# A change to a kernel

A Trainium2 kernel in raw Bass. Each change is traced through the code before it is run; then its result is given, and at the end why.

## The inputs

From the reference program:

~~~python
D_MODEL = 1024
BATCH = 1
SEQ = 256
DEPTH = 1
SSM_WIDTH = D_MODEL
SSM_GROUP = 16
SSM_GROUPS = SSM_WIDTH // SSM_GROUP
SSM_STATE = 64
SSM_CHUNK = 128
DT_MIN = 1e-3
DT_MAX = 1e-1
HEAD_DIM = 64
HEADS_PER_GROUP = D_MODEL // 128
DILATED_GROUPS = ((128, 1), (512, 4), (2048, 16))
N_DIL = len(DILATED_GROUPS)
ATTN_WIDTH = HEADS_PER_GROUP * HEAD_DIM
QKV_WIDTH = N_DIL * ATTN_WIDTH
ROPE_DIM = HEAD_DIM // 4
ROPE_THETA = 500000.0
Q_BLOCK = 128
NEG_INF = -1e30
EPS = 1e-6
SPLITS = (SSM_WIDTH, SSM_WIDTH, QKV_WIDTH, QKV_WIDTH, QKV_WIDTH, ATTN_WIDTH, D_MODEL, D_MODEL)
IN_WIDTH = sum(SPLITS)
HG_HEADS = 4
HG_DK = 128
HG_DV = 128
HG_WIDTH = HG_HEADS * HG_DK
HG_CHUNK = 64
DA_HEADS = 4
DA_HEAD = 64
DA_VDIM = 2 * DA_HEAD
DA_QK_WIDTH = DA_HEADS * 2 * DA_HEAD
DA_WIDTH = DA_HEADS * DA_VDIM
ROPE_THETA_2 = 10000.0
N_GROUPS = 4
EXPERTS_PER_GROUP = 8
N_EXPERTS = N_GROUPS * EXPERTS_PER_GROUP
TOP_K = 2
D_FF_EXPERT = 512
MOE_BLOCK = 128
def setup_inputs(seed=0):
    out = dict(first_inputs(seed))
    for name, value in second_inputs(seed + 1).items():
        if name != "x":
            out[name + "_2"] = value
    return out
def setup_inputs(seed=0):
    import zlib
    import numpy as np
    out = dict(_drawn_inputs(seed))
    spreads = {}
    factors = {'norm_w': 3.113,
     'lam_re': 200.0,
     'lam_im': 2.731,
     'b_re': 2.885,
     'b_im': 4.164,
     'c_im': 2.961,
     'q_norm_w': 3.795,
     'k_norm_w': 4.434,
     'hg_out_norm_2': 28.88,
     'da_k_norm_2': 15.481,
     'da_out_norm_2': 107.351,
     'b_router_group_2': 29.112,
     'b_router_expert_2': 31.856,
     'norm_mix_2': 2.956,
     'da_q_norm_2': 4.734,
     'norm_moe_2': 7.776}
    for name, (base, spread) in spreads.items():
        noise = np.random.default_rng([zlib.crc32(name.encode()), seed]).standard_normal(out[name].shape)
        drawn = base * np.exp(spread * noise) if base else spread * noise
        out[name] = __import__('jax').numpy.asarray(drawn.astype(out[name].dtype))
    for name, factor in factors.items():
        out[name] = (out[name] * factor).astype(out[name].dtype)
    return out
~~~

## The kernel

This version passes the check below. Parts that the changes do not touch are left out, as marked.

~~~python
import math
from contextlib import ExitStack
import numpy as np
import concourse.bass as bass
from concourse import mybir
F32 = mybir.dt.float32
I32 = mybir.dt.int32
ALU = mybir.AluOpType
ACT = mybir.ActivationFunctionType
AX = mybir.AxisListType
P = 128
T = 256
D = 1024
KD = D // P
TT = T // P
# ... lines 16 to 19 left out
HALF_PI = math.pi / 2
# ... lines 21 to 25 left out
ATT_TOKENS = np.arange(T).reshape(P, 2).T
# ... lines 27 to 33 left out
def constants():
# ... lines 35 to 40 left out
    for i in range(2):
        t, s = ATT_TOKENS[i][:, None], ATT_TOKENS.reshape(1, T)
# ... lines 43 to 65 left out
        self.sem, self.made = sem, 0
# ... lines 67 to 70 left out
def link(eng, ins, sig):
    eng.wait_ge(sig.sem, mark(ins, sig))
# ... lines 73 to 86 left out
    def after_read(self, eng, s):
        eng.wait_ge(self.free[s % self.n], s // self.n + 1)
# ... lines 89 to 104 left out
STEPS = 18
# ... lines 106 to 124 left out
def qk_columns(inputs):
    gains = np.concatenate([inputs["q_norm_w"][0], inputs["k_norm_w"][0]])
    gains = np.concatenate([np.ones((6, 16), np.float32), gains[:, 16:]], 1)
    return np.concatenate([gains, gains], 1).T
def column_layout(inputs):
    return np.concatenate([inputs[name][0].reshape(KD, P).T for name in ("norm_w", "d_skip")], 1)
# ... lines 131 to 161 left out
def build(nc, A, out):
    stack = ExitStack()
    with stack:
# ... lines 165 to 173 left out
        hT = sb("hT", [P, KD, T])
        con = sb("con", [P, NCONST])
        small = sb("small", [P, 1024])
        psum = stack.enter_context(nc.psum_tensor("psum", [P, 8, 512], F32))
        banks = [psum[:, i, :] for i in range(8)]
# ... lines 179 to 184 left out
        def carve(start, sizes):
            got, at = [], start
            for n in sizes:
                got.append(area[:, at:at + n])
                at += n
            assert at <= 18944, at
# ... lines 191 to 232 left out
        work = mem[:, 4 * UNIT:6 * UNIT]
        phase = work[:, 0:1024].rearrange("p (b n) -> p b n", b=2)
        sin_t = work[:, 1024:2048].rearrange("p (b n) -> p b n", b=2)
        cos_t = work[:, 2048:3072].rearrange("p (b n) -> p b n", b=2)
        tmp_a, tmp_b = work[:, 3584:4096], work[:, 4096:4608]
        rot_re, rot_im = work[:, 4608:5120], work[:, 5120:5632]
        scan_re = work[:, 5632:6656].rearrange("p (b n) -> p b n", b=2)
        scan_im = work[:, 6656:7680].rearrange("p (b n) -> p b n", b=2)
        pool_tmp = work[:, 7680:8192]
        uT_, BTr_, BTi_, CTr_, CTi_, fa_, fb_, Hr_, Hi_, ptmp2, qT_, kT_, v_ = carve(
            0, [2048, 1024, 1024, 1024, 1024, 512, 512, 1024, 1024, 512, 3072, 3072, 3072])
        uT = uT_.rearrange("p (j t) -> p j t", j=8)
        BTr, BTi = (b.rearrange("p (j s) -> p j s", j=8) for b in (BTr_, BTi_))
        CTr, CTi = (b.rearrange("p (j s) -> p j s", j=8) for b in (CTr_, CTi_))
        fa, fb = (b.rearrange("p (t n) -> p t n", t=32) for b in (fa_, fb_))
        Hr, Hi = (b.rearrange("p (b n) -> p b n", b=2) for b in (Hr_, Hi_))
        qT, kT = (b.rearrange("p (g h t) -> p g h t", g=3, h=4) for b in (qT_, kT_))
        v_tok = v_.rearrange("p (i g n) -> p i g n", i=2, g=3)
        c_raw = [kT_[:, 0:1024], kT_[:, 1024:2048]]
        c_tmp = [qT_[:, 0:1024], qT_[:, 1024:2048]]
        setup_tmp = v_[:, 0:512].rearrange("p (t n) -> p t n", t=32)
        prm = v_[:, 512:512 + 20 * 32].rearrange("p (a t) -> p a t", a=20)
        (LR, LI, DT, LRDT, LIDT, RN, SN, AB, CS, ABR, ABI, DEN, RDEN, NR, T1, T2, T3, T4, FRE, NFIM) = range(20)
        stag = [xres[:, :, :].rearrange("p i n -> p (i n)")[:, 0:1024], xres[:, :, :].rearrange("p i n -> p (i n)")[:, 1024:2048],
                xn[:, :, :].rearrange("p i n -> p (i n)")[:, 0:1024]]
        sq_tmp = xn[:, 1, :]
        normw = small[:, 0:8]
        dskip = small[:, 8:16]
        ss = small[:, 16:18]
        rstd = small[:, 18:20]
        pst = small[:, 20:148].rearrange("p (a t) -> p a t", a=4)
# ... lines 264 to 270 stand in the diff
        ropang = small[:, 534:550].rearrange("p (i n) -> p i n", i=2)
        roprn = small[:, 550:566].rearrange("p (i n) -> p i n", i=2)
        ropsin = small[:, 566:582].rearrange("p (i n) -> p i n", i=2)
        ropcos = small[:, 582:598].rearrange("p (i n) -> p i n", i=2)
        hss = [small[:, 972 + 16 * n:988 + 16 * n] for n in range(3)]
        hrs = [small[:, 646 + 16 * n:662 + 16 * n] for n in range(3)]
        small_diag = v_[:, 2048:2304]
        ropt = small[:, 700:956].rearrange("p (n m) -> p n m", n=2)
        mx = small[:, 640:642]
        sm = small[:, 642:644]
        rs = small[:, 644:646]
        pj = Banks([banks[0], banks[1]], [sem("pj0_full"), sem("pj1_full")], [sem("pj0_free"), sem("pj1_free")])
        tp = Banks([banks[2], banks[3]], [sem("tp0_full"), sem("tp1_full")], [sem("tp0_free"), sem("tp1_free")])
        PJ_U, PJ_QKV, PJ_ATT, PJ_GLU, PJ_ZA, PJ_SO, PJ_AO, PJ_WO, PJ_END1 = (
            0, 8, 34, 50, 58, 62, 66, 70, 74)
        TP_X, TP_QK, TP_ATT, TP_M, TP_END1 = 0, 1, 13, 29, 33
        def att_fill(a):
            return PJ_ATT + min(2 * a + 2, 15)
        def zs_fill(m):
            return PJ_ATT + max(2 * m - 1, 0)
        for name, s in ([(f"u{n}", PJ_U + 4 * n + 3) for n in range(2)]
                        + [(name, PJ_QKV + dense_at(name) + 1) for name in DENSE]
                        + [(f"zs{n}", zs_fill(4 * n + 3)) for n in range(2)]
                        + [(f"glu{n}", PJ_GLU + 4 * n + 3) for n in range(2)]
                        + [(f"so{n}", PJ_SO + 2 * n + 1) for n in range(2)]
                        + [("za", PJ_ZA + 3)]
                        + [("ao", PJ_AO + 3)] + [(f"wo{n}", PJ_WO + 2 * n + 1) for n in range(2)]):
            last_fill[name] = s
        con_in, con2_in, x_in, xT_in, par_in, misc_in, bt_in, ct_in, xre_in, cols_in = (sem(s) for s in (
            "con_in", "con2_in", "x_in", "xT_in", "par_in", "misc_in", "bt_in", "ct_in", "xre_in", "cols_in"))
        act1, dve1, pool1 = Signal(sem("act_step1")), Signal(sem("dve_step1")), Signal(sem("pool_step1"))
        sq_done, var_done, diag_ready, hT_ready = sem("sq_done"), sem("var_done"), sem("diag_ready"), sem("hT_ready")
        dt_ready, decay_in, decay_ready = sem("dt_ready"), sem("decay_in"), sem("decay_ready")
        prm_ready, c_step, c_scaled = sem("prm_ready"), Signal(sem("c_step")), sem("c_scaled")
        phase_ready, trig_ready = Signal(sem("phase_ready")), Signal(sem("trig_ready"))
        bu_full, bu_free = sem("bu_full"), Signal(sem("bu_free"))
        scan_done, state_ready, y_part = Signal(sem("scan_done")), Signal(sem("state_ready")), sem("y_part")
        y_free = Signal(sem("y_free"))
        sq_ready = sem("sq_ready")
        rope_in, rope_ready = sem("rope_in"), sem("rope_ready")
        hrs_ready, qk_ready, tables_ready = sem("hrs_ready"), Signal(sem("qk_ready")), sem("tables_ready")
        y_all = sem("y_all")
        lb2 = small[:, 8:16].rearrange("p (r h) -> p r h", r=2)
        hgain = small[:, 28:156]
        dgain = small[:, 156:284].rearrange("p (c n) -> p c n", c=2)
        ogain = small[:, 284:412]
        lamv = small[:, 412:668].rearrange("p (r n) -> p r n", r=4)
        par2_in = sem("par2_in")
        mixw = small[:, 956:964]
        ssq2, ss2, rstd2 = small[:, 964:968].rearrange("p (c i) -> p c i", c=2), small[:, 968:970], small[:, 970:972]
        mixw_in, sq2_done, ss2_ready, root2_ready = (sem(s) for s in ("mixw_in", "sq2_done", "ss2_ready", "root2_ready"))
        xT2_full, diag2_ready, rows2_full, rows2_ready, hT2_ready = (sem(s) for s in (
            "xT2_full", "diag2_ready", "rows2_full", "rows2_ready", "hT2_ready"))
        diag2, rows2, square2 = work[:, 0:256], work[:, 256:512], work[:, 512:2560]
        PAIRS = 16
        p_sb = [work[:, 1024 * n:1024 * n + 1024].rearrange("p (w n) -> p w n", w=2) for n in range(2)]
        pT = [work[:, 2048 + 1024 * n:3072 + 1024 * n].rearrange("p (w n) -> p w n", w=2) for n in range(2)]
        oT = work[:, 4608:5632].rearrange("p (j t) -> p j t", j=4)
        gate_a = work[:, 5632:6656].rearrange("p (j t) -> p j t", j=4)
        gs_, m_, oaT_, mT_ = carve(2048, [2048, 2048, 1024, 2048])
        ths_, tha_ = ring[:, 3, 0:2048], ring[:, 3, 2048:4096]
        zs2_ = mT_
        gs, mT, zs2 = (b.rearrange("p (j t) -> p j t", j=8) for b in (gs_, mT_, zs2_))
# ... lines 334 to 340 stand in the diff
        s_full, s_free, m_ready, p_ready = sem("s_full"), Signal(sem("s_free")), Signal(sem("m_ready")), sem("p_ready")
        pn_ready = sem("pn_ready")
        gel_in, gel_th, g_ready = sem("gel_in"), sem("gel_th"), sem("g_ready")
        zt_ready, glu_used = sem("zt_ready"), sem("glu_used")
        th_za, oa_ready, m_done, x1_done = sem("th_za"), sem("oa_ready"), sem("m_done"), Signal(sem("x1_done"))
        th_s_ready, th_a_ready = sem("th_s_ready"), sem("th_a_ready")
        ATT_STEPS = HEADS
        def heads_and_tile(a):
            return a // 2, a % 2
        def att_fills(a):
            return range(TP_ATT + 2 * a, TP_ATT + 2 * a + 2)
        scope = ExitStack()
        block = scope.enter_context(nc.Block())
        @block.sync
        def _(sp):
            sp.dma_start(con[:, 0:NCONST1], A["constants"][:, 0:NCONST1]).then_inc(con_in, 16)
            sp.dma_start(xres[:, :, :], A["x"][0].rearrange("(i p) n -> p i n", p=P)).then_inc(x_in, 16)
            sp.dma_start(small[:, 0:16], A["columns"]).then_inc(cols_in, 16)
            sp.dma_start(hT[:, :, :], A["xT"]).then_inc(xT_in, 16)
            sp.dma_start(prm[:, 0:3, :].rearrange("p a t -> p (a t)"), A["ssm_par"]).then_inc(par_in, 16)
            load_unit(sp, 0)
            for n, dst in enumerate((BTr_, BTi_)):
                sp.dma_start(dst, A["ssm_b"][n]).then_inc(bt_in, 16)
            load_unit(sp, 1)
            for n in range(2):
                sp.dma_start(c_raw[n], A["ssm_c"][n]).then_inc(ct_in, 16)
            sp.dma_start(con[:, NCONST1:], A["constants"][:, NCONST1:]).then_inc(con2_in, 16)
            for n in range(2, 2 + len(DENSE) + 2):
                load_unit(sp, n)
            sp.wait_ge(qk_ready.sem, 6)
            for s in range(2):
                tp.after_read(sp, TP_QK + 10 + s)
# ... lines 373 to 376 left out
        def _(pool):
            for c, name in enumerate(("q_norm_w", "k_norm_w")):
                pool.dma_start(qkw[:, 3 * c:3 * c + 3, :], A[name][0, :, 0:16].partition_broadcast(P)).then_inc(misc_in, 16)
            pool.dma_start(qk_col, A["qk_columns"]).then_inc(misc_in, 16)
# ... lines 381 to 393 left out
            for pr in range(PAIRS):
# ... lines 395 to 403 left out
                link(pool, pool.tensor_tensor(Hi[:, b], Hi[:, b], ptmp2, ALU.add), state_ready)
            pool.wait_ge(y_free.sem, 8)
# ... lines 406 to 416 left out
        def _(act):
# ... lines 418 to 420 left out
            act.activation(xn[:, 0, :], xres[:, 0, :], ACT.Square, accum_out=ss[:, 0:1])
            act.activation(xn[:, 1, :], xres[:, 1, :], ACT.Square, accum_out=ss[:, 1:2]).then_inc(sq_done, 1)
            act.wait_ge(sq_done, 1)
            act.activation(rstd, ss, ACT.Sqrt, scale=1.0 / D, bias=eps).then_inc(var_done, 1)
            act.wait_ge(par_in, 16)
            act.activation(prm[:, DT, :], prm[:, DT, :], ACT.Exp).then_inc(dt_ready, 1)
            act.wait_ge(decay_in, 1)
            act.activation(mag_c, prm[:, LRDT, :], ACT.Exp)
            act.activation(prm[:, SN, :], frac_c, ACT.Sin, scale=TURN)
            link(act, act.activation(prm[:, AB, :], frac_c, ACT.Abs), act1)
            act.activation(prm[:, CS, :], prm[:, AB, :], ACT.Sin, scale=-TURN, bias=halfpi).then_inc(decay_ready, 1)
            def take_u(j):
                pj.to_read(act, PJ_U + j)
                pj.emptied(act.activation(uT[:, j, :], pj.tile(j)[:, 0:256], ACT.Copy), PJ_U + j)
            def trig(pr):
                b = pr % 2
                act.wait_ge(phase_ready.sem, pr + 1)
                if pr >= 2:
                    act.wait_ge(state_ready.sem, pr - 1)
                mark(act.activation(sin_t[:, b], phase[:, b], ACT.Abs, bias=quarter_off), act1)
                link(act, act.activation(cos_t[:, b], phase[:, b], ACT.Abs), act1)
                mark(act.activation(sin_t[:, b], sin_t[:, b], ACT.Abs, bias=half_off), act1)
                link(act, act.activation(cos_t[:, b], cos_t[:, b], ACT.Abs, bias=half_off), act1)
                act.activation(sin_t[:, b], sin_t[:, b], ACT.Sin, scale=TURN, bias=halfpi_off)
                link(act, act.activation(cos_t[:, b], cos_t[:, b], ACT.Sin, scale=TURN, bias=halfpi_off), trig_ready)
            for j in range(4):
                take_u(j)
            trig(0)
            for j in range(4, 6):
                take_u(j)
            trig(1)
            for j in range(6, 8):
                take_u(j)
            act.wait_ge(rope_in, 1)
            act.activation(ropsin, ropang, ACT.Sin)
            link(act, act.activation(roprn, ropang, ACT.Abs), act1)
# ... lines 457 to 463 stand in the diff
                    name, i = DENSE[d // 2], d % 2
                    s = PJ_QKV + d
                    pj.to_read(act, s)
                    c = int(name[-1])
                    if name[:-1] in "qk":
                        u = 3 * "qk".index(name[:-1]) + c
                        if u >= 3:
                            for q in range(2):
                                tp.to_read(act, TP_QK + 2 * (u - 3) + q)
                        dst = stag[u % 3][:, 512 * i:512 * i + 512]
                    elif name[:-1] == "v":
                        dst = v_tok[:, i, c, :]
                    else:
                        dst = (th_s if name[:-1] == "rs" else th_a)[:, i, 512 * c:512 * c + 512]
                    pj.emptied(act.activation(dst, pj.tile(s)[:, :], ACT.Copy), s)
                    if name[:-1] in "qk":
                        pj.after_read(act, s)
                        for n in range(8 * i, 8 * i + 8):
                            ins = act.activation(sq_tmp[:, 64 * n:64 * n + 64], stag[u % 3][:, 64 * n:64 * n + 64], ACT.Square,
                                                 accum_out=hss[u % 3][:, n:n + 1])
                        if i == 1:
                            ins.then_inc(sq_ready, 1)
                            act.wait_ge(sq_ready, u + 1)
                            act.activation(hrs[u % 3], hss[u % 3], ACT.Sqrt, scale=1.0 / HD, bias=eps).then_inc(hrs_ready, 1)
                if h >= 5 and h % 2 == 1 and (h - 5) // 2 < 6:
                    w = (h - 5) // 2
                    dst = (qT, kT)[w // 3][:, w % 3]
                    for q in range(2):
                        s = TP_QK + 2 * w + q
# ... lines 493 to 507 stand in the diff
                act.activation(zt[a % 2], pj.tile(zs_fill(a))[:, 0:256], ACT.Tanh, scale=0.5).then_inc(zt_ready, 1)
                if a >= 2:
                    pj.to_read(act, att_fill(a - 2))
                for w, s in enumerate(att_fills(a)):
                    tp.to_read(act, s)
                    tp.emptied(act.activation(pT[a % 2][:, w], tp.tile(s)[:, :], ACT.Copy), s)
            for s in range(2):
                pj.after_read(act, PJ_QKV + 24 + s)
            for i in range(2):
                act.activation(th_s[:, i, :], th_s[:, i, :], ACT.Tanh, scale=0.5).then_inc(th_s_ready, 1)
            for m in range(8):
                s = PJ_GLU + m
                pj.to_read(act, s)
                if m >= 2:
                    act.wait_ge(glu_used, m - 1)
                else:
                    pj.after_read(act, zs_fill(6 + m))
                pj.emptied(act.activation(zt[m % 2], pj.tile(s)[:, 0:256], ACT.Tanh, scale=0.25), s)
            for j in range(4):
                s = PJ_ZA + j
                pj.to_read(act, s)
                act.activation(gate_a[:, j, :], pj.tile(s)[:, 0:256], ACT.Tanh, scale=0.5).then_inc(th_za, 1)
            for i in range(2):
                act.activation(th_a[:, i, :], th_a[:, i, :], ACT.Tanh, scale=0.5).then_inc(th_a_ready, 1)
            act.wait_ge(glu_used, 8)
            for s in range(TP_M, TP_M + 4):
                tp.to_read(act, s)
                n = s - TP_M
                tp.emptied(act.activation(mT_[:, 512 * n:512 * n + 512], tp.tile(s)[:, :], ACT.Copy, scale=1.0 / 16), s)
            act.activation(rstd2, eps.to_broadcast([P, 2]), ACT.Sqrt)
            for n in range(4):
                i, c = n % 2, n // 2
                pj.after_read(act, PJ_WO + n)
                ins = act.activation(square2[:, 512 * n:512 * n + 512], xres[:, i, 512 * c:512 * c + 512], ACT.Square, accum_out=ssq2[:, c, i:i + 1])
                ins.then_inc(sq2_done, 1)
            act.wait_ge(ss2_ready, 1)
            act.activation(rstd2, ss2, ACT.Sqrt, scale=1.0 / D, bias=eps).then_inc(root2_ready, 1)
# ... lines 545 to 547 left out
        def _(pe):
            pe.wait_ge(con_in, 16)
            pe.wait_ge(diag_ready, 1)
            pe.matmul(tp.tile(TP_X)[:, 0:256], C("ones"), small_diag, start=True, stop=True).then_inc(tp.full[TP_X % 2], 1)
            def project_u(n, m):
                w = unit_ready(pe, f"u{n}")
                s = PJ_U + 4 * n + m
                pj.to_fill(pe, s)
                for k in range(KD):
                    if s == 0:
                        pe.wait_ge(hT_ready, k + 1)
                    ins = pe.matmul(pj.tile(s)[:, 0:256], w[:, k, P * m:P * m + P], hT[:, k, :], start=(k == 0), stop=(k == KD - 1))
                pj.filled(ins, s)
            def inputs_of_pair(pr):
                if pr >= 1:
                    pe.wait_ge(bu_free.sem, pr)
                j = pr // 2
                for w in range(2):
                    q = 2 * (pr % 2) + w
                    r = slice(32 * q, 32 * q + 32)
                    for n, BT in enumerate((BTr, BTi)):
                        ins = pe.matmul(banks[4 + w][:, 256 * n:256 * n + 256], BT[r, j, :], uT[r, j, :], start=True, stop=True)
                ins.then_inc(bu_full, 1)
            def outputs_of_pair(pr):
                pe.wait_ge(state_ready.sem, pr + 1)
                j = pr // 2
                if pr % 2 == 0 and j >= 2:
                    pe.wait_ge(y_free.sem, j - 1)
                for w in range(2):
                    q = 2 * (pr % 2) + w
                    dst = banks[6 + j % 2][32 * q:32 * q + 32, 0:256]
                    b, c = pr % 2, slice(256 * w, 256 * w + 256)
# ... lines 580 to 585 stand in the diff
            pj.after_read(pe, PJ_U)
            inputs_of_pair(0)
            for m in range(4):
                project_u(1, m)
                if m == 1:
                    inputs_of_pair(1)
            for s in range(2):
                pj.after_read(pe, PJ_U + 6 + s)
            pe.wait_ge(c_scaled, 1)
# ... lines 595 to 607 stand in the diff
                    pe.wait_ge(qk_ready.sem, w + 1)
                    for q in range(2):
                        s = TP_QK + 2 * w + q
                        tp.to_fill(pe, s)
                        for hp in range(2):
                            for i2 in range(2):
# ... lines 614 to 633 stand in the diff
                    tp.to_fill(pe, s)
                    for c in range(4):
                        ins = pe.transpose(tp.tile(s)[:, P * c:P * c + P], p_sb[a % 2][:, w, P * c:P * c + P], ident)
                    tp.filled(ins, s)
            def weigh_values(a):
                for s in att_fills(a):
                    tp.after_read(pe, s)
                j, i = heads_and_tile(a)
                s = att_fill(a)
                pj.to_fill(pe, s)
                for c, (tile, g) in enumerate(((0, 0), (1, 0), (i, 1), (i, 2))):
                    for w in range(2):
                        h = 2 * j + w
                        ins = pe.matmul(pj.tile(s)[64 * w:64 * w + 64, 0:P], v_tok[:, tile, g, 64 * h:64 * h + 64],
                                        pT[a % 2][:, w, P * c:P * c + P], start=(c == 0), stop=(c == 3), tile_position=(0, 64 * w))
# ... lines 649 to 656 stand in the diff
                w = unit_ready(pe, f"zs{a // 4}")
                pj.to_fill(pe, zs_fill(a))
                pj.filled(project_t(pe, w, a % 4, pj.tile(zs_fill(a))[:, 0:256], hT), zs_fill(a))
                if a >= 1:
                    weigh_values(a - 1)
                turn_p(a)
            weigh_values(ATT_STEPS - 1)
            def project_all(names, first, lhs):
                for n, name in enumerate(names):
                    w = unit_ready(pe, name)
                    for i in range(2):
                        s = first + 2 * n + i
                        pj.to_fill(pe, s)
                        pj.filled(project(pe, w, i, pj.tile(s)[:, :], lhs), s)
            pe.wait_ge(g_ready, 2)
            for m in range(8):
                w = unit_ready(pe, f"glu{m // 4}")
                pj.to_fill(pe, PJ_GLU + m)
                pj.filled(project_t(pe, w, m % 4, pj.tile(PJ_GLU + m)[:, 0:256], uT), PJ_GLU + m)
            w = unit_ready(pe, "za")
            for j in range(4):
                pj.to_fill(pe, PJ_ZA + j)
                pj.filled(project_t(pe, w, j, pj.tile(PJ_ZA + j)[:, 0:256], hT), PJ_ZA + j)
            pe.wait_ge(glu_used, 8)
            project_all(["so0", "so1"], PJ_SO, gs)
            pe.wait_ge(oa_ready, 4)
            w = unit_ready(pe, "ao")
            for n in range(4):
                s = PJ_AO + n
                pj.to_fill(pe, s)
# ... lines 687 to 701 left out
            for n in range(4):
# ... lines 703 to 706 left out
                if n == 2:
                    pe.wait_ge(s_free.sem, ATT_STEPS)
# ... lines 709 to 720 left out
        def _(dve):
# ... lines 722 to 736 left out
            link(dve, dve.scalar_tensor_tensor(out=R(LIDT), in0=R(LI), scalar=1.0 / (2 * math.pi), in1=R(DT), op0=ALU.mult, op1=ALU.mult), dve1)
# ... lines 738 to 770 left out
            def rope_angles():
# ... lines 772 to 775 left out
                link(dve, dve.tensor_scalar(roprn, ropang, 1.0 / (2 * math.pi), None, ALU.mult), dve1)
                link(dve, dve.tensor_scalar(roprn, roprn, ROUND, ROUND, ALU.add, ALU.subtract), dve1)
                c1 = 6.28125
                c2 = float(np.float32(np.round((2 * math.pi - c1) * 2 ** 20) / 2 ** 20))
                c3 = 2 * math.pi - c1 - c2
# ... lines 781 to 794 left out
            def rotate_and_scan(pr):
                b = pr % 2
                if pr + 1 < PAIRS:
# ... lines 798 to 808 left out
                link(dve, dve.tensor_tensor(two(tmp_b), two(sin_t[:, b]), bur, ALU.mult), bu_free)
                rotated = mark(dve.tensor_tensor(rot_im, tmp_a, tmp_b, ALU.subtract), dve1)
                if pr >= 2:
                    dve.wait_ge(state_ready.sem, pr - 1)
                for part, (dst, src) in enumerate(((scan_re, rot_re), (scan_im, rot_im))):
                    if part:
                        after(rotated)
                    for w in range(2):
                        c = slice(256 * w, 256 * w + 256)
# ... lines 818 to 820 left out
            def skip(j):
                dve.wait_ge(y_part, 2 * j + 2)
                link(dve, dve.scalar_tensor_tensor(out=uT[:, j, :], in0=uT[:, j, :], scalar=dskip[:, j:j + 1],
                                                   in1=banks[6 + j % 2][:, 0:256], op0=ALU.mult, op1=ALU.add), y_free)
            def norm_rope(w):
                x4 = stag[w % 3].rearrange("p (i h n) -> p i h n", i=2, h=8)
                x3 = stag[w % 3].rearrange("p (h n) -> p h n", h=16)
                dve.wait_ge(hrs_ready, w + 1)
                link(dve, dve.reciprocal(hrs[w % 3], hrs[w % 3]), dve1)
                link(dve, dve.tensor_tensor(x3, x3, bc(hrs[w % 3].unsqueeze(2), [P, 16, 64]), ALU.mult), dve1)
                t0, t1 = (ropt[:, n, :].rearrange("p (i h n) -> p i h n", i=2, h=8) for n in range(2))
                cos1, sin2, cos2, sin1 = (bc(rope_by_gain[:, a, w].unsqueeze(2), [P, 2, 8, 8]) for a in range(4))
                x1, x2 = x4[:, :, :, 0:8], x4[:, :, :, 8:16]
                t2, t3 = (a.rearrange("p (i h n) -> p i h n", i=2, h=8) for a in rope_tmp)
                mark(dve.tensor_tensor(t0, x1, cos1, ALU.mult), dve1)
                mark(dve.tensor_tensor(t1, x2, sin2, ALU.mult), dve1)
                mark(dve.tensor_tensor(t2, x2, cos2, ALU.mult), dve1)
                link(dve, dve.tensor_tensor(t3, x1, sin1, ALU.mult), dve1)
                mark(dve.tensor_tensor(x1, t0, t1, ALU.subtract), dve1)
                link(dve, dve.tensor_tensor(x2, t2, t3, ALU.add), qk_ready)
            angle_sums(0)
            decay_factors()
            rope_angles()
            for pr in range(PAIRS):
                rotate_and_scan(pr)
                if pr == 3:
                    dve.wait_ge(rope_ready, 1)
                    dve.wait_ge(con2_in, 16)
                    for a, (turn, half) in enumerate(((ropcos, 0), (ropsin, 1), (ropcos, 1), (ropsin, 0))):
                        ins = dve.tensor_tensor(rope_by_gain[:, a], bc(turn.unsqueeze(1), [P, 6, 2, 8]),
                                                bc(qkw[:, :, 8 * half:8 * half + 8].unsqueeze(2), [P, 6, 2, 8]), ALU.mult)
                    ins.then_inc(tables_ready, 1)
                    dve.wait_ge(tables_ready, 1)
                    for s in range(2):
                        pj.after_read(dve, PJ_U + 6 + s)
                if pr >= 3 and pr % 2 == 1 and (pr - 3) // 2 < 6:
# ... lines 857 to 863 stand in the diff
                if a >= 2:
                    for s in att_fills(a - 2):
                        tp.to_read(dve, s)
                link(dve, dve.scalar_tensor_tensor(out=p_sb[a % 2], in0=psum[:, 4 + 2 * (a % 2):6 + 2 * (a % 2), :], scalar=ATT_SCALE,
                                                   in1=bc(C(f"mask{i}").unsqueeze(1), [P, 2, 512]), op0=ALU.mult, op1=ALU.add), s_free)
                top = nmax[:, 2 * a:2 * a + 2]
                link(dve, dve.tensor_reduce(top, p_sb[a % 2], AX.X, ALU.max), dve1)
                link(dve, dve.tensor_scalar(top, top, -1.0, None, ALU.mult), m_ready)
            def norm_rows(a):
                dve.wait_ge(p_ready, a + 1)
                link(dve, dve.reciprocal(rrec[:, 2 * a:2 * a + 2], rsum[:, 2 * a:2 * a + 2]), dve1)
                for w in range(2):
                    n = 2 * a + w
                    ins = dve.tensor_scalar(p_sb[a % 2][:, w], p_sb[a % 2][:, w], rrec[:, n:n + 1], None, ALU.mult)
                ins.then_inc(pn_ready, 1)
            def take_output(a):
                j, i = heads_and_tile(a)
# ... lines 881 to 894 stand in the diff
                    mask_and_max(a + 1)
                s = zs_fill(a)
                dve.wait_ge(zt_ready, a + 1)
                pj.emptied(dve.scalar_tensor_tensor(out=zs2[:, a, :], in0=zt[a % 2], scalar=1.0, in1=pj.tile(s)[:, 0:256],
                                                    op0=ALU.add, op1=ALU.mult), s)
                if a >= 1:
                    take_output(a - 1)
            take_output(ATT_STEPS - 1)
            for n in range(2):
                y = uT_[:, 1024 * n:1024 * n + 1024]
                dve.wait_ge(gel_th, n + 1)
                dve.scalar_tensor_tensor(out=y, in0=gel[1 + n], scalar=1.0, in1=y, op0=ALU.add, op1=ALU.mult).then_inc(g_ready, 1)
            dve.wait_ge(g_ready, 2)
            for m in range(8):
                s = PJ_GLU + m
                if m < 2:
                    pj.after_read(dve, zs_fill(6 + m))
                pj.after_read(dve, s)
                link(dve, dve.scalar_tensor_tensor(out=gs[:, m, :], in0=zt[m % 2], scalar=1.0, in1=uT[:, m, :], op0=ALU.add,
                                                   op1=ALU.mult), dve1)
                dve.tensor_tensor(gs[:, m, :], gs[:, m, :], zs2[:, m, :], ALU.mult).then_inc(glu_used, 1)
            for j in range(4):
                s = PJ_ZA + j
                dve.wait_ge(th_za, j + 1)
                pj.emptied(dve.scalar_tensor_tensor(out=gate_a[:, j, :], in0=gate_a[:, j, :], scalar=1.0, in1=pj.tile(s)[:, 0:256],
                                                    op0=ALU.add, op1=ALU.mult), s)
                pj.after_read(dve, s)
                dve.tensor_tensor(oaT[:, j, :], oT[:, j, :], gate_a[:, j, :], ALU.mult).then_inc(oa_ready, 1)
            for n in range(4):
                s = PJ_SO + n
                i, c = n % 2, slice(512 * (n // 2), 512 * (n // 2) + 512)
# ... lines 926 to 929 left out
            for n in range(4):
                s = PJ_AO + n
                i, c = n % 2, slice(512 * (n // 2), 512 * (n // 2) + 512)
# ... lines 933 to 941 left out
            for n in range(4):
                s = PJ_WO + n
                i, c = n % 2, slice(512 * (n // 2), 512 * (n // 2) + 512)
# ... lines 945 to 1060 left out
        def _(act):
            act.wait_ge(lbe_in, 1)
            act.activation(lb2, lb2, ACT.Exp).then_inc(lbe_ready, 1)
            act.wait_ge(lam_in, 1)
            act.activation(lsum, lsum, ACT.Exp).then_inc(lam_ready, 1)
# ... lines 1066 to 1079 left out
            act.activation(e1_, d_, ACT.Exp)
            act.activation(e2_, d_, ACT.Exp, scale=-1.0)
            act.activation(e3_, k_end_diff, ACT.Exp, scale=-1.0)
            act.activation(eend, by_chunk(b_)[:, :, 63], ACT.Exp)
            act.activation(e4_, b_, ACT.Exp).then_inc(exp_ready, 1)
            for i in range(2):
                evacuate(dstag[1][:, 512 * i:512 * i + 512], PJ_DK + i)
            def head_sqrt(n):
                act.wait_ge(dss_ready, n + 1)
                act.activation(drs, dss, ACT.Sqrt, scale=1.0 / 64, bias=eps).then_inc(drs_ready, 1)
            def evacuate_turned(dst, first, n, scale=1.0):
                for s in range(first, first + n):
                    tp.to_read(act, s)
                    at = 512 * (s - first)
                    tp.emptied(act.activation(dst[:, at:at + 512], tp.tile(s)[:, :], ACT.Copy, scale=scale), s)
# ... lines 1095 to 1102 left out
            for i in range(2):
                pj.to_read(act, PJ_HOG + i)
                act.activation(og[:, i, :], pj.tile(PJ_HOG + i)[:, :], ACT.Tanh, scale=0.5).then_inc(th_hog, 1)
            evacuate_turned(ket_, TP_KE, 2)
            act.wait_ge(oss_ready, 1)
            act.activation(ors, oss, ACT.Sqrt, scale=1.0 / P, bias=eps).then_inc(ors_ready, 1)
            for a, h, q, nk in da_pieces():
# ... lines 1110 to 1112 left out
                for w in range(2):
                    n = 2 * a + w
                    ins = act.activation(dp_sb[a % 2][:, w, 0:nk], ds_sb[a % 2][:, w, 0:nk], ACT.Exp, bias=dmax[:, n:n + 1],
                                         accum_out=dsum[:, n:n + 1])
# ... lines 1117 to 1120 left out
                pj.emptied(act.activation(dst, pj.tile(s)[:, :], ACT.Tanh, scale=0.5), s)
                if a >= 2:
                    pj.to_read(act, da_fill(a - 2))
                if a == 0:
                    evacuate_turned(hgT_, TP_HG, 2, scale=0.5)
# ... lines 1126 to 1128 left out
            act.activation(ors, oss, ACT.Sqrt, scale=1.0 / P, bias=eps).then_inc(odr_ready, 1)
            evacuate_turned(daT_, TP_DO, 2)
            evacuate_turned(m2T_, TP_M2, 4, scale=0.5)
            for n in range(4):
                i, c = n % 2, n // 2
                pj.after_read(act, PJ_WOUT + n)
                act.activation(xn[:, i, 512 * c:512 * c + 512], xres[:, i, 512 * c:512 * c + 512], ACT.Square,
                               accum_out=ssq3[:, c, i:i + 1]).then_inc(sq3_done, 1)
# ... lines 1137 to 1142 left out
            act.activation(rstd3, ss3, ACT.Sqrt, scale=1.0 / D, bias=eps).then_inc(var3_done, 1)
        @block.tensor
        def _(pe):
# ... lines 1146 to 1178 left out
            for c in range(4):
                half = slice(64 * (c % 2), 64 * (c % 2) + 64)
                for h in range(4):
                    at = 64 * (2 * h + c // 2)
                    ins = pe.matmul(tp.tile(TP_ST)[half, at:at + 64], krel[:, h, 64 * c:64 * c + 64], qrel[:, h, 64 * c:64 * c + 64],
# ... lines 1184 to 1188 left out
            for c in range(3):
                half, i = slice(64 * (c % 2), 64 * (c % 2) + 64), c // 2
# ... lines 1191 to 1195 left out
            for i in range(2):
                s = PJ_O + i
                pj.to_fill(pe, s)
                for c in (2 * i, 2 * i + 1):
                    half = slice(64 * (c % 2), 64 * (c % 2) + 64)
# ... lines 1201 to 1209 left out
            def da_scores(a, h, q, nk):
                if a == 0:
                    pe.wait_ge(state_done.sem, 3)
                elif a >= 2:
                    pe.wait_ge(ds_free.sem, a - 1)
                for w in range(2):
                    r = slice(64 * w, 64 * w + 64)
# ... lines 1217 to 1299 left out
        def _(dve):
# ... lines 1301 to 1313 left out
            link(dve, dve.tensor_scalar(lam, lam, 0.8 - 0.6 * math.exp(-0.3 * 0), None, ALU.add), dve2)
            link(dve, dve.tensor_scalar(ogain, ogain, 1.0 - (0.8 - 0.6 * math.exp(-0.3 * 0)), None, ALU.mult), dve2)
# ... lines 1316 to 1429 left out
            for n in range(4):
                s = PJ_BHG + n
                i, c = n % 2, slice(512 * (n // 2), 512 * (n // 2) + 512)
# ... lines 1433 to 1436 left out
            for n in range(4):
                s = PJ_BDA + n
                i, c = n % 2, slice(512 * (n // 2), 512 * (n // 2) + 512)
# ... lines 1440 to 1446 left out
            for n in range(4):
                s = PJ_WOUT + n
                i, c = n % 2, slice(512 * (n // 2), 512 * (n // 2) + 512)
# ... lines 1450 to 1465 left out
        def tile3(*shape):
# ... lines 1467 to 1471 left out
            elif len(shape) == 3:
# ... lines 1473 to 1493 left out
        def sweeps_over_groups(eng, group_body, before_sweep=None):
# ... lines 1495 to 1498 left out
            n = eng.value_load(sweeps[0:1, 0:1], min_val=1, max_val=T // SLOTS)
# ... lines 1500 to 1509 left out
        def _(sp):
# ... lines 1511 to 1524 left out
            n = sp.value_load(sweeps[0:1, 0:1], min_val=1, max_val=T // SLOTS)
# ... lines 1526 to 1535 left out
        def _(act):
            act.wait_ge(rstd3_ready, 1)
            for i in range(2):
                act.activation(xn[:, i, :], xres[:, i, :], ACT.Copy, scale=rstd3[:, i:i + 1]).then_inc(xn3_ready, 1)
            act.activation(warm, eps, ACT.Exp)
            act.wait_ge(exp_in3, 2)
            act.activation(gexp, gexp, ACT.Exp)
            act.activation(ediff, ediff, ACT.Exp).then_inc(exp_out3, 1)
            def group(it, g, s, half):
# ... lines 1545 to 1547 left out
                act.activation(th_, banks[0], ACT.Tanh, scale=0.5).then_inc(th_ready, 1)
                act.wait_ge(hidT_full, it + 1)
                act.activation(hidT_, banks[7], ACT.Copy, scale=0.5).then_inc(hidT_ready, 1)
# ... lines 1551 to 1625 left out
        def _(dve):
# ... lines 1627 to 1662 left out
            select(slice(0, GROUP_OF)).then_inc(sel_ready, 1)
# ... lines 1664 to 1679 left out
            def group(it, g, s, half):
# ... lines 1681 to 1685 left out
                for half_of, signal in enumerate((xg_low, xg_high)):
                    ks = slice(4 * half_of, 4 * half_of + 4)
# ... lines 1688 to 1704 left out
            def next_places(s):
                dve.wait_ge(out_done, 64)
                step(dve.tensor_scalar(place[:, :, 0:EXPERTS], place[:, :, 0:EXPERTS], float(SLOTS), None, ALU.subtract))
                select(slice(0, GROUP_OF)).then_inc(shifted, 1)
# ... lines 1709 to 1711 left out
def kernel(**inputs):
# ... lines 1713 to 1718 left out
    laid_out["xT"] = source["x"][0].reshape(T, KD, P).transpose(2, 1, 0)
    laid_out["columns"] = column_layout(source)
    laid_out["qk_columns"] = qk_columns(source)
    laid_out["att_positions"] = source["positions"][0][ATT_TOKENS.T]
# ... lines 1723 to 1730 left out
    out = nc.dram_tensor("out_0", (1, T, D), F32, kind="ExternalOutput").ap()
# ... lines 1732 to 1734 left out
~~~

## The check

Each version is built for the chip and then run in the instruction-level simulator with its race detector on. The run must end, and the outputs must be finite and agree with the reference within bounds. A version can fail by a data race, a semaphore race, a deadlock, NaN or inf, wrong values, a read of memory that it has not written, or a refusal by the build. The simulator fills memory that was never written with NaN and refuses most reads of bytes that still belong to an earlier tile.

## Change 1, to the kernel above

~~~diff
--- before.py
+++ after.py
@@ -264,7 +264,7 @@
         mag_c, ang_c, frac_c = (pst[:, a, :] for a in range(3))
         qkw = small[:, 148:244].rearrange("p (c n) -> p c n", c=6)
         rope_tmp = [small[:, 244 + 128 * n:372 + 128 * n] for n in range(2)]
-        qk_col = small[:, 632:638]
+        qk_col = small[:, 694:700]
         rope_by_gain = work[:, 3072:3456].rearrange("p (a c i n) -> p a c i n", a=4, c=6, i=2)
         posi = sb("posi", [P, 2], I32)
         posf = small[:, 532:534]
@@ -334,7 +334,7 @@
         oaT = oaT_.rearrange("p (j t) -> p j t", j=4)
         m_tok, th_s, th_a = (b.rearrange("p (i n) -> p i n", i=2) for b in (m_, ths_, tha_))
         zt = [work[:, 6656 + 256 * n:6912 + 256 * n] for n in range(2)]
-        gel = [gs_[:, 0:1024], m_[:, 0:1024], m_[:, 1024:2048]]
+        gel = [gs_[:, 0:1024], gs_[:, 1024:2048], m_[:, 0:1024]]
         rsum = small[:, 700:716]
         rrec = small[:, 716:732]
         nmax = small[:, 732:748]
@@ -457,7 +457,19 @@
             act.activation(ropcos, roprn, ACT.Sin, scale=-1.0, bias=halfpi).then_inc(rope_ready, 1)
             act.wait_ge(c_scaled, 1)
             act.wait_ge(misc_in, 64)
+            def gelu_tanh(n):
+                act.wait_ge(gel_in, n + 1)
+                act.activation(gel[1 + n], gel[1 + n], ACT.Tanh, scale=math.sqrt(2 / math.pi)).then_inc(gel_th, 1)
+            def exponentials(a):
+                act.wait_ge(m_ready.sem, a + 1)
+                for w in range(2):
+                    n = 2 * a + w
+                    ins = act.activation(p_sb[a % 2][:, w], p_sb[a % 2][:, w], ACT.Exp, bias=nmax[:, n:n + 1], accum_out=rsum[:, n:n + 1])
+                ins.then_inc(p_ready, 1)
             for h in range(STEPS):
+                if h == STEPS - 1:
+                    gelu_tanh(0)
+                    exponentials(0)
                 if 2 <= h + 1 < PAIRS:
                     trig(h + 1)
                 for d in dense_of(h):
@@ -493,15 +505,10 @@
                         tp.to_read(act, s)
                         tp.emptied(act.activation(dst[:, 2 * q:2 * q + 2, :].rearrange("p h t -> p (h t)"), tp.tile(s)[:, :], ACT.Copy,
                                                   scale=qk_col[:, w:w + 1]), s)
-            for n in range(2):
-                act.wait_ge(gel_in, n + 1)
-                act.activation(gel[1 + n], gel[1 + n], ACT.Tanh, scale=math.sqrt(2 / math.pi)).then_inc(gel_th, 1)
+            gelu_tanh(1)
             for a in range(ATT_STEPS):
-                act.wait_ge(m_ready.sem, a + 1)
-                for w in range(2):
-                    n = 2 * a + w
-                    ins = act.activation(p_sb[a % 2][:, w], p_sb[a % 2][:, w], ACT.Exp, bias=nmax[:, n:n + 1], accum_out=rsum[:, n:n + 1])
-                ins.then_inc(p_ready, 1)
+                if a:
+                    exponentials(a)
                 pj.to_read(act, zs_fill(a))
                 if a >= 2:
                     pj.after_read(act, zs_fill(a - 2))
@@ -580,6 +587,20 @@
                     pe.matmul(dst, CTr[:, j, 32 * q:32 * q + 32], Hr[:, b, c], start=True, stop=False, tile_position=(0, 32 * q))
                     ins = pe.matmul(dst, CTi[:, j, 32 * q:32 * q + 32], Hi[:, b, c], start=False, stop=True, tile_position=(0, 32 * q))
                 ins.then_inc(y_part, 1)
+            def scores(a):
+                if a == 0:
+                    pe.wait_ge(bu_free.sem, PAIRS)
+                elif a == 1:
+                    pe.wait_ge(y_free.sem, 8)
+                else:
+                    pe.wait_ge(s_free.sem, a - 1)
+                j, i = heads_and_tile(a)
+                for g, at, keys in ((0, 0, slice(0, T)), (1, T, slice(P * i, P * i + P)), (2, T + P, slice(P * i, P * i + P))):
+                    for w in range(2):
+                        r = slice(64 * w, 64 * w + 64)
+                        ins = pe.matmul(banks[4 + 2 * (a % 2) + w][:, at:at + keys.stop - keys.start],
+                                        qT[r, g, j, P * i:P * i + P], kT[r, g, j, keys], start=True, stop=True)
+                ins.then_inc(s_full, 1)
             for m in range(4):
                 project_u(0, m)
             pe.wait_ge(bt_in, 32)
@@ -595,13 +616,19 @@
             for h in range(STEPS):
                 if 2 <= h < PAIRS:
                     inputs_of_pair(h)
+                if h >= PAIRS:
+                    outputs_of_pair(h - 2)
+                if h == STEPS - 1:
+                    for s in range(2):
+                        tp.after_read(pe, TP_QK + 10 + s)
+                    scores(0)
                 for d in dense_of(h):
                     w = unit_ready(pe, DENSE[d // 2])
                     s = PJ_QKV + d
                     pj.to_fill(pe, s)
                     of_tokens = project_att if DENSE[d // 2][0] in "qkv" else lambda *of: project(*of, hT)
                     pj.filled(of_tokens(pe, w, d % 2, pj.tile(s)[:, :]), s)
-                if h >= 2:
+                if 2 <= h < PAIRS:
                     outputs_of_pair(h - 2)
                 if h >= 5 and h % 2 == 1 and (h - 5) // 2 < 6:
                     w = (h - 5) // 2
@@ -614,20 +641,6 @@
                                 ins = pe.transpose(tp.tile(s)[:, 256 * hp + P * i2:256 * hp + P * i2 + P],
                                                    stag[w % 3][:, 512 * i2 + P * (2 * q + hp):512 * i2 + P * (2 * q + hp) + P], ident)
                         tp.filled(ins, s)
-            def scores(a):
-                if a == 0:
-                    pe.wait_ge(bu_free.sem, PAIRS)
-                elif a == 1:
-                    pe.wait_ge(y_free.sem, 8)
-                else:
-                    pe.wait_ge(s_free.sem, a - 1)
-                j, i = heads_and_tile(a)
-                for g, at, keys in ((0, 0, slice(0, T)), (1, T, slice(P * i, P * i + P)), (2, T + P, slice(P * i, P * i + P))):
-                    for w in range(2):
-                        r = slice(64 * w, 64 * w + 64)
-                        ins = pe.matmul(banks[4 + 2 * (a % 2) + w][:, at:at + keys.stop - keys.start],
-                                        qT[r, g, j, P * i:P * i + P], kT[r, g, j, keys], start=True, stop=True)
-                ins.then_inc(s_full, 1)
             def turn_p(a):
                 pe.wait_ge(pn_ready, a + 1)
                 for w, s in enumerate(att_fills(a)):
@@ -649,8 +662,6 @@
                 pj.filled(ins, s)
             for s in range(2):
                 pj.after_read(pe, PJ_QKV + 24 + s)
-                tp.after_read(pe, TP_QK + 10 + s)
-            scores(0)
             for a in range(ATT_STEPS):
                 if a + 1 < ATT_STEPS:
                     scores(a + 1)
@@ -857,7 +868,12 @@
                     norm_rope((pr - 3) // 2)
                 if pr >= 3 and pr % 2 == 1:
                     skip((pr - 3) // 2)
-            skip(7)
+            def gelu_inside(n):
+                y = uT_[:, 1024 * n:1024 * n + 1024]
+                link(dve, dve.tensor_tensor(gel[0], y, y, ALU.mult), dve1)
+                link(dve, dve.tensor_scalar(gel[0], gel[0], 0.044715, 1.0, ALU.mult, ALU.add), dve1)
+                dve.tensor_tensor(gel[1 + n], gel[0], y, ALU.mult).then_inc(gel_in, 1)
+                dve.wait_ge(gel_in, n + 1)
             def mask_and_max(a):
                 j, i = heads_and_tile(a)
                 dve.wait_ge(s_full, a + 1)
@@ -881,14 +897,10 @@
                 s = att_fill(a)
                 pj.to_read(dve, s)
                 pj.emptied(dve.tensor_copy(oT[:, j, :].rearrange("p (n r) -> p r n", r=2)[:, i, :], pj.tile(s)[:, 0:P]), s)
-            dve.wait_ge(state_ready.sem, PAIRS)
-            for n in range(2):
-                y = uT_[:, 1024 * n:1024 * n + 1024]
-                link(dve, dve.tensor_tensor(gel[0], y, y, ALU.mult), dve1)
-                link(dve, dve.tensor_scalar(gel[0], gel[0], 0.044715, 1.0, ALU.mult, ALU.add), dve1)
-                dve.tensor_tensor(gel[1 + n], gel[0], y, ALU.mult).then_inc(gel_in, 1)
-                dve.wait_ge(gel_in, n + 1)
+            gelu_inside(0)
+            skip(7)
             mask_and_max(0)
+            gelu_inside(1)
             for a in range(ATT_STEPS):
                 norm_rows(a)
                 if a + 1 < ATT_STEPS:
~~~

### Trace

1. Hunks in order.
 - `qk_col` moves from `small[:, 632:638]` to `small[:, 694:700]`.
 - `gel[1]` moves to `gs_[:, 1024:2048]` and `gel[2]` to `m_[:, 0:1024]`; `gel[0]` stays.
 - ACT: `gelu_tanh` and `exponentials` become functions. `gelu_tanh(0)` and `exponentials(0)` run at the start of h = 17; `gelu_tanh(1)` runs after the loop; `exponentials(a)` runs in the loop for a ≥ 1.
 - PE: `scores` is defined earlier. For h = 16 and 17 `outputs_of_pair(h - 2)` precedes the dense fills. At h = 17 there are two `tp.after_read` waits and `scores(0)`.
 - PE: the old definition, the old `tp.after_read` pair and the old `scores(0)` go away.
 - DVE: the order becomes `gelu_inside(0)`, `skip(7)`, `mask_and_max(0)`, `gelu_inside(1)`; `dve.wait_ge(state_ready.sem, PAIRS)` is removed.

2. Does `small[:, 694:700]` meet another live range? `hrs` is 646 + 16n for n = 0..2, ending at 694. `ropt` and `rsum` begin at 700, and `lamv` ends at 668. The six columns fit in the gap. The Pool DMA `pool.dma_start(qk_col, ...)` still fills them, and ACT passes `act.wait_ge(misc_in, 64)` before its step loop. The width stays 6 and `scale=qk_col[:, w:w + 1]` stays a [P, 1] pointer.

3. What does leaving 632:638 buy? Those columns lie in `lamv` (412:668), a later parameter buffer. Pool passes `pool.wait_ge(y_free.sem, 8)` and then lines that are left out. `y_free` 8 comes from `skip(7)`, which now follows PE's `outputs_of_pair(15)` ahead of `tp.after_read(pe, TP_QK + 10 + s)`, so it need not follow ACT's last `qk_col` read. At 694:700 the column is clear of `lamv`. Other small ranges that ACT touched inside 412:668 are `hrs[0]` and `hrs[1]`: DVE consumes them in `norm_rope` at pr ≤ 13, before `skip(7)`. `dskip` (8:16, shared with `lb2`) is last read by `skip(7)` itself.

4. Where do the `gel` buffers lie? First carve: uT 0:2048, BTr 2048:3072, BTi 3072:4096, CTr 4096:5120, CTi 5120:6144. Second carve from 2048: gs_ 2048:4096, m_ 4096:6144. So `gel[0]` = BTr, `gel[1]` = BTi, `gel[2]` = CTr. The total does not grow.

5. Is BTr/BTi free when `gelu_inside(0)` writes it? PE reads both in `inputs_of_pair(15)`, at h = 15, whose last matmul increments `bu_full` to 16. DVE's `rotate_and_scan(15)` consumes that result. Its wait stands in left-out lines, but the printed `tensor_tensor(two(tmp_b), two(sin_t[:, b]), bur, ...)` reads the product, so DVE is behind it. The Trainium skill's TensorE page says matmuls start and end in program order, so the earlier BT reads are done too. ACT writes `gel[1]` only after `gel_in` 1. This closes on `bu_full`.

6. Are the uT columns final? For n = 0, `uT_[:, 0:1024]` is j = 0..3. `skip((pr - 3) // 2)` gives skip(0) at pr 3 and skip(3) at pr 9, up to skip(6) at pr 15, each a `link`, which waits for its own mark. For n = 1, j = 4..7 includes skip(7), which is issued and waited for before `gelu_inside(1)`. PE's uT reads ended with `bu_full` 16. Both are final.

7. Is CTr free when `gelu_inside(1)` writes `gel[2]`? `skip(7)` waits `y_part` at 2·7 + 2 = 16, incremented by the last matmul of `outputs_of_pair(15)`, the last reader of CTr. Closed. `gel[0]` is rewritten there as well: its only reader was the third DVE instruction of n = 0, followed by `dve.wait_ge(gel_in, n + 1)`.

8. Does the removed `state_ready` wait leave Pool unordered? `mask_and_max(1)` writes `p_sb[1]` = work 1024:2048, which is `sin_t`; ACT writes `pT` over `cos_t` and `zt` (6656:7168) over `scan_im`. The chain is Pool's `state_ready` 16, PE's `pe.wait_ge(state_ready.sem, pr + 1)` with pr = 15, PE's `y_part` 16, DVE's `skip(7)`. All `p_sb` writes follow `skip(7)`. ACT's `zt` and `pT` writes follow `gelu_tanh(1)`, which waits for `gel_in` 2, after `skip(7)`. Only `gelu_inside(0)` and ACT's `gelu_tanh(0)` run ahead of Pool, and they touch uT, BTr and BTi. `p_sb[0]` covers `phase`, which ACT last read in trig(15); DVE's pair 15 uses that trig result. `zs2` over Hr/Hi is behind `y_part` 16.

9. Can the early waits deadlock?
 - ACT h = 17 waits `gel_in` 1. DVE reaches it after skip(6), needing `y_part` 14 from `outputs_of_pair(13)`, on PE at h = 15. ACT is past its h = 15 and h = 16 evacuations by then.
 - ACT then waits `m_ready` 1: DVE needs skip(7) and `s_full` 1. PE at h = 17 issues `outputs_of_pair(15)`, the two `tp.after_read` and `scores(0)` before the h = 17 dense fills, so none waits for an ACT evacuation of step 17.
 - The `tp.after_read` pair: slots 11 and 12 need free[1] ≥ 6 and free[0] ≥ 7. ACT evacuates w = 5 at h = 15. Met.
 - PE h = 16: `outputs_of_pair(14)` needs `y_free` 6 from skip(5), issued at pr = 13, and `state_ready` 15. Its dense fills are drained by ACT at h = 16.
 - Pool's pair 15 needs trig(15), issued by ACT at h = 14.
No cycle appears.

10. Are output pairs skipped or doubled? h = 2..15 gives pairs 0..13 by the later branch; h = 16, 17 give 14, 15 by the earlier one. Sixteen calls, in order, so `y_part` ends at 16.

11. Does `scores(0)` meet its operands and banks? It writes banks 4 and 5 after `bu_free` 16, so DVE's bu reads are done. Banks 6 and 7 are left to `skip(7)` until `scores(1)` waits `y_free` 8. qT and kT are whole: ACT evacuates the TP_QK slots in order and the waits cover the last two. DVE reading bank 7 while PE writes 4 and 5 is a different bank, so the PSUM page's collision rule is not touched.

12. Steady loop: a = 0 skips `exponentials`; `norm_rows(0)` waits `p_ready` 1, which h = 17 supplied. PE `scores(1)` then `turn_p(0)` on `pn_ready` 1. `mask_and_max(1)` makes `m_ready` 2 and at a = 1 ACT runs `exponentials(1)`. In the last trip each index runs once. `rsum` and `nmax` overlay `ropt`, last used by DVE in `norm_rope(5)`, before `m_ready` 1.

13. Tail: `y = (gel[1 + n] + 1) * y` waits `gel_th`. The glu writes into `gs` overlay `gel[0]` and `gel[1]`, but follow `dve.wait_ge(g_ready, 2)`. The `m_tok` overlay of `gel[2]` comes later still. All operands of `gelu_inside` and `gelu_tanh` are SBUF and the functions are unchanged; every new Python function is defined before its call.

14. Weighing: no fault follows from the printed lines. The riskiest new access is `gelu_inside(0)` writing BTr and BTi before the last outputs; `bu_full` 16, behind pair 15's rotation, closes it. Next is the early `scores(0)`, closed by `bu_free` 16 and the two `tp.after_read`. The residue is in left-out lines of Pool and SP. The forecast is a pass.

Verdict before the run: it passes the check (chance of passing: 88 in 100).

### Result

The version passed the check. It also gave the right result on a Trainium2 chip.

## Why change 1 passed

A near version failed with a data race:

~~~text
RaceCondition: Single-core race (core 0)
WRITE(small) without proper synchronization with prior op READ(small) which is Activation instruction #253, but this WRITE is only synchronized with Activation instructions through #250. The current op is SDMA packets on SWDGE queue 0 (qPoolDynamic) engines 0,1,2,3,4,5,6,7,8,9,10,11,12,13,14,15 (#11 on engine 0).
Prior Instruction I-785 : ACT Activation wait:S[tp0_full]>=7 out=[dt.float32@mem_set+39936:[[43520, 128], [1, 512]]] in=[dt.float32@psum_set+1024:[[4096, 128], [1, 512]], 0, dt.float32@small_set+637:[[1024, 128], [1, 1]], 0] func=ActivationFunctionType.Copy  update:S[tp0_free]++1
[cut]
~~~

From that version to this one:

~~~diff
--- before.py
+++ after.py
@@ -265,5 +265,5 @@
         qkw = small[:, 148:244].rearrange("p (c n) -> p c n", c=6)
         rope_tmp = [small[:, 244 + 128 * n:372 + 128 * n] for n in range(2)]
-        qk_col = small[:, 632:638]
+        qk_col = small[:, 694:700]
         rope_by_gain = work[:, 3072:3456].rearrange("p (a c i n) -> p a c i n", a=4, c=6, i=2)
         posi = sb("posi", [P, 2], I32)
~~~

The easiest break was `qk_col`. ACT reads it as `scale=qk_col[:, w:w + 1]`, last for w = 5 at h = 15. Pool's `pool.wait_ge(y_free.sem, 8)` is met by `skip(7)`, which needs only `outputs_of_pair(15)`. The change issues those outputs before the h = 17 dense fills and before `tp.after_read(pe, TP_QK + 10 + s)`, so `y_free` 8 no longer implies that ACT's last read is over.

The near version kept `qk_col = small[:, 632:638]`. Its message names an ACT Copy reading `small_set+637`, column w = 5, waiting `tp0_full` 7 (slot 12). It conflicts with a `qPoolDynamic` write ordered only through Activation #250, against the read's #253. The write's columns are cut; likely they are `lamv` (412:668), the printed later buffer over column 637.

`qk_col = small[:, 694:700]` lies after `hrs[2]` (678:694) and before `ropt` (700:956), outside `lamv`. The rule, from the code and message: a DMA overwriting a buffer must be ordered after its last reader.

In the earlier kernel, the h = 17 fills preceded `outputs_of_pair(15)`; their `pj.to_fill` likely waited for ACT evacuations after #253. `dense_of` is left out, so this stays likely.

The trace in hindsight. The forecast was right. Step 3 decided it: it linked the new address to `lamv` and the earlier `y_free` 8. The near run bears out the race on the old address; `lamv` and `y_free` as its other side stay inferred, since the Pool lines and the write's columns are not printed.

Step 3 is false where it says "Other small ranges that ACT touched inside 412:668 are `hrs[0]` and `hrs[1]`". ACT also touches `ropang`, `roprn`, `ropsin` and `ropcos`, 534:598. They are safe: DVE waits `rope_ready` 1 at pr = 3. `hrs[1]`, 662:678, lies only partly inside.

Step 14 ranks `gelu_inside(0)` as the riskiest new access, which no run shown tests; the near run shows that without the move the break is at the `qk_col` read, which is not a new access.

Step 7 is false in "its only reader was the third DVE instruction of n = 0": the second, `tensor_scalar(gel[0], gel[0], ...)`, reads it too. Its `link` waits for it, so the conclusion stands.

Step 5 rested on a left-out DVE wait, and steps 3 and 14 on left-out Pool lines; the pass settles these doubts for the checker, and the chip's output was right.

To carry over. When a change issues earlier the work whose completion semaphore releases a later DMA, list every buffer that DMA can overwrite and check that the semaphore still implies the last read of each by every engine.
